# A change to a kernel

A Trainium2 kernel in raw Bass. Each change is traced through the code before it is run; then its result is given, and at the end why.

## The inputs

From the reference program:

~~~python
D_MODEL = 2048
BATCH = 1
SEQ = 256
DEPTH = 1
D_MIX = D_MODEL
POOL_WIDTH = D_MIX // 4
POOL_WINDOWS = (2, 4, 8, 16)
POOL_GROUPS = len(POOL_WINDOWS)
POOL_GROUP_DIM = POOL_WIDTH // POOL_GROUPS
CONV_WIDTH = D_MIX // 4
CONV_HEADS = 4
CONV_K = 3
NSA_WIDTH = D_MIX - POOL_WIDTH - CONV_WIDTH
HEAD_DIM = 128
NSA_HEADS = NSA_WIDTH // HEAD_DIM
NSA_KV_HEADS = 2
NSA_GROUP = NSA_HEADS // NSA_KV_HEADS
KV_DIM = NSA_KV_HEADS * HEAD_DIM
N_BRANCH = 3
CMP_LEN = 32
CMP_STRIDE = 16
CMP_HIDDEN = 256
SEL_LEN = 64
N_SELECT = 16
SEL_FORCE = 1.0e4
WINDOW = 512
WIN_Q_BLOCK = 128
SEL_Q_BLOCK = 32
D_IN = POOL_WIDTH + 3 * CONV_WIDTH + NSA_WIDTH + 6 * KV_DIM + N_BRANCH * NSA_HEADS
N_GROUPS_MOE = 4
EXPERTS_PER_GROUP = 8
N_EXPERTS = N_GROUPS_MOE * EXPERTS_PER_GROUP
D_EXPERT = 256
TOP_K_EXPERTS = 2
EPS = 1e-6
NEG = -1e30
kernel_name = 'hybrid_pool_conv_nsa_hmoe'
_drawn_inputs = setup_inputs
def setup_inputs(seed: int = 0) -> dict:
    key = jax.random.key(seed)
    ks = jax.random.split(key, 24)
    L = DEPTH
    def nrm(k, shape, fan_in):
        return jax.random.normal(k, shape, jnp.float32) * (fan_in ** -0.5)
    def gain(k, shape):
        return 1.0 + 0.05 * jax.random.normal(k, shape, jnp.float32)
    return {
        'x': jax.random.normal(ks[0], (BATCH, SEQ, D_MODEL), jnp.float32),
        'norm1_w': gain(ks[1], (L, D_MODEL)),
        'w_in': nrm(ks[2], (L, D_MODEL, D_IN), D_MODEL),
        'pool_w': nrm(ks[3], (L, POOL_GROUPS, POOL_GROUP_DIM, POOL_GROUP_DIM), POOL_GROUP_DIM),
        'pool_scale': gain(ks[4], (L, POOL_WIDTH)),
        'conv_w': nrm(ks[5], (L, CONV_K, CONV_WIDTH), CONV_K),
        'cmp_pe_k': 0.02 * jax.random.normal(ks[6], (L, CMP_LEN, HEAD_DIM), jnp.float32),
        'cmp_w1_k': nrm(ks[7], (L, CMP_LEN, HEAD_DIM, CMP_HIDDEN), CMP_LEN * HEAD_DIM),
        'cmp_w2_k': nrm(ks[8], (L, CMP_HIDDEN, HEAD_DIM), CMP_HIDDEN),
        'cmp_pe_v': 0.02 * jax.random.normal(ks[9], (L, CMP_LEN, HEAD_DIM), jnp.float32),
        'cmp_w1_v': nrm(ks[10], (L, CMP_LEN, HEAD_DIM, CMP_HIDDEN), CMP_LEN * HEAD_DIM),
        'cmp_w2_v': nrm(ks[11], (L, CMP_HIDDEN, HEAD_DIM), CMP_HIDDEN),
        'q_norm_w': gain(ks[12], (L, HEAD_DIM)),
        'k_norm_w': gain(ks[13], (L, N_BRANCH, HEAD_DIM)),
        'w_out': nrm(ks[14], (L, D_MIX, D_MODEL), D_MIX),
        'norm2_w': gain(ks[15], (L, D_MODEL)),
        'router_grp_w': nrm(ks[16], (L, D_MODEL, N_GROUPS_MOE), D_MODEL),
        'router_grp_b': 0.01 * jax.random.normal(ks[17], (L, N_GROUPS_MOE), jnp.float32),
        'router_exp_w': nrm(ks[18], (L, D_MODEL, N_EXPERTS), D_MODEL),
        'router_exp_b': 0.01 * jax.random.normal(ks[19], (L, N_EXPERTS), jnp.float32),
        'exp_w_gate': nrm(ks[20], (L, N_EXPERTS, D_MODEL, D_EXPERT), D_MODEL),
        'exp_w_up': nrm(ks[21], (L, N_EXPERTS, D_MODEL, D_EXPERT), D_MODEL),
        'exp_w_down': nrm(ks[22], (L, N_EXPERTS, D_EXPERT, D_MODEL), D_EXPERT),
    }
def setup_inputs(seed=0):
    import zlib
    import numpy as np
    out = dict(_drawn_inputs(seed))
    spreads = {}
    factors = {'cmp_pe_k': 7.327,
     'cmp_pe_v': 8.0,
     'q_norm_w': 4.905,
     'k_norm_w': 5.041,
     'router_grp_b': 8.0,
     'router_exp_b': 8.0}
    for name, (base, spread) in spreads.items():
        noise = np.random.default_rng([zlib.crc32(name.encode()), seed]).standard_normal(out[name].shape)
        drawn = base * np.exp(spread * noise) if base else spread * noise
        out[name] = __import__('jax').numpy.asarray(drawn.astype(out[name].dtype))
    for name, factor in factors.items():
        out[name] = (out[name] * factor).astype(out[name].dtype)
    return out
~~~

## The kernel

This version passes the check below. Parts that the changes do not touch are left out, as marked.

~~~python
from contextlib import ExitStack
import numpy as np
import concourse.bass as bass
from concourse import mybir
F32 = mybir.dt.float32
F32R = mybir.dt.float32r
I32 = mybir.dt.int32
ACT = mybir.ActivationFunctionType
ALU = mybir.AluOpType
AX = mybir.AxisListType.X
P = 128
S = 256
TT = S // P
D = 2048
KC = D // P
# ... lines 16 to 22 left out
NGRP, EPG = 4, 8
NEXP = NGRP * EPG
F = 256
EPS = 1e-6
NEG = -1e30
# ... lines 28 to 33 left out
RAW, SPL = 6, 3
N_IN, N_CMP, N_OUT = 36, 8, 16
T_CMP = N_IN
T_OUT = T_CMP + N_CMP
T_MOE = T_OUT + N_OUT
# ... lines 39 to 45 stand in the diff
    ctx = ExitStack()
    with ctx:
        def sem(name):
            return ctx.enter_context(nc.semaphore(name))
        def keep(name, shape, dt=F32):
            return ctx.enter_context(nc.sbuf_tensor(name, shape, dt))
# ... lines 52 to 54 left out
        x1 = keep("x1", [P, TT, D])
        ident = keep("ident", [P, P])
# ... lines 57 to 60 left out
        iota = keep("iota", [P, P])
        zero_r = keep("zero_r", [P, P], F32R)
        edge = keep("edge", [P, 4, 16])
        rows = keep("rows", [N_ROWS, P])
        cols = keep("cols", [P, N_ROWS])
        w2 = keep("w2", [P, 2, 2, HD])
        gates = keep("gates", [P, TT, NGATE])
        rbias = keep("rbias", [P, NGRP + NEXP])
# ... lines 69 to 74 stand in the diff
                return [es.enter_context(nc.sbuf_tensor(*t)) for t in tensors]
        def region(size, *phases):
            got = [phase(*p) for p in phases]
            ctx.enter_context(nc.sbuf_tensor(f"region{region.n}", [P, size // 4], F32))
# ... lines 79 to 92 stand in the diff
            [("kvcT", [P, 4, S], F32), ("pad0", [P, 1024], F32), ("pA", [P, 4, S], F32), ("pB", [P, 4, S], F32),
             ("wg_lo", [P, KC, NGATE], F32R), ("etmp", [P, 4, 16], F32), ("pad1", [P, 2048 - 384 - 64], F32),
# ... lines 95 to 101 stand in the diff
            8192,
            [("qT", [P, NH, S], F32)],
            [("norm2b", [P, D], F32)],
            [("sel", [P, TT, P], F32), ("selT", [P, S], F32R), ("hgate", [P, F], F32), ("hval", [P, F], F32),
             ("hT_hi", [P, 2, P], F32R), ("hT_lo", [P, 2, P], F32R)],
        )
        ((kT, vnat, znat, cT, poolw, hs, hsT, vc, kcn, kcT, smx), (rt, rw36)) = region(
            23040,
            [("kT", [P, 2, NKV, S], F32), ("vnat", [P, TT, 2, NKV * HD], F32),
             ("znat", [P, TT, 512], F32), ("cT", [P, 4, S], F32),
             ("poolw", [P, 4, P], F32), ("hs", [2 * NC_, 2, CH], F32), ("hsT", [P, 4, 2 * NC_], F32),
             ("vc", [NC_, NKV, HD], F32), ("kcn", [2 * NC_, HD], F32), ("kcT", [P, 2 * NC_], F32),
# ... lines 114 to 117 left out
        ps = ctx.enter_context(nc.psum_tensor("ps", [P, 8, 512], F32))
        raw_in = [sem(f"raw_in{i}") for i in range(RAW)]
        hi_ready, lo_ready, tile_used = sem("hi_ready"), sem("lo_ready"), sem("tile_used")
        x_in, norm1_in, small_in, norm2_in = sem("x_in"), sem("norm1_in"), sem("small_in"), sem("norm2_in")
        masks_ready = sem("masks_ready")
        pool_step, dve_step, act_step = sem("pool_step"), sem("dve_step"), sem("act_step")
        xsq_ready, xms_ready, xrt_ready, xn_ready = sem("xsq_ready"), sem("xms_ready"), sem("xrt_ready"), sem("xn_ready")
        xpose_done, xhi_ready, xlo_ready = sem("xpose_done"), sem("xhi_ready"), sem("xlo_ready")
        cols_done, cols_ready = sem("cols_done"), sem("cols_ready")
        znat_ready, post_done, zT_used = sem("znat_ready"), sem("post_done"), sem("zT_used")
        sq_ready, ms_ready, rt_ready = sem("sq_ready"), sem("ms_ready"), sem("rt_ready")
        v_kept, cT_ready, pT_ready, kvcT_ready = sem("v_kept"), sem("cT_ready"), sem("pT_ready"), sem("kvcT_ready")
        pooled_ready, pooly_done, poolhi_ready = sem("pooled_ready"), sem("pooly_done"), sem("poolhi_ready")
        convy_ready, convhi_ready = sem("convy_ready"), sem("convhi_ready")
        wghi_ready, wglo_ready, gate_done, gexp_ready = sem("wghi_ready"), sem("wglo_ready"), sem("gate_done"), sem("gexp_ready")
        blkf_ready, blkhi_ready, blklo_ready = sem("blkf_ready"), sem("blkhi_ready"), sem("blklo_ready")
        hs_ready, hsT_done, hsT_ready = sem("hs_ready"), sem("hsT_done"), sem("hsT_ready")
        kcv_done, kcsq_ready, kcms_ready, kcrt_ready = sem("kcv_done"), sem("kcsq_ready"), sem("kcms_ready"), sem("kcrt_ready")
        kcn_ready, kcT_done, kcT_ready, vc_ready = sem("kcn_ready"), sem("kcT_done"), sem("kcT_ready"), sem("vc_ready")
# ... lines 137 to 146 stand in the diff
        silu_ready, h_ready, hT_done = sem("silu_ready"), sem("h_ready"), sem("hT_done")
        hThi_ready, hTlo_ready, yghi_ready, yglo_ready = sem("hThi_ready"), sem("hTlo_ready"), sem("yghi_ready"), sem("yglo_ready")
        scat_done, scat_added, stored = sem("scat_done"), sem("scat_added"), sem("stored")
        col = lambda k: cols[:, k:k + 1]
        def over(ap, dim, shape):
            return ap.unsqueeze(dim).to_broadcast(shape)
# ... lines 153 to 171 left out
        def _(sp):
            def slot_free(n):
                sp.wait_ge(lo_ready, n - RAW + 1)
            sp.dma_start(x1[:, :, :], x.rearrange("(t p) n -> p t n", p=P)).then_inc(x_in, 16)
            sp.dma_start(norm1b[:, :], norm1_w.partition_broadcast(P)).then_inc(norm1_in, 16)
            for n in range(T_MOE):
# ... lines 178 to 191 left out
                if n == T_OUT + LEAD + RAW:
                    sp.wait_ge(olo_ready, 4)
# ... lines 194 to 204 left out
            def group_loads(q, grp):
                n0 = first_of(q)
# ... lines 207 to 217 left out
            sp.wait_ge(routed, 1)
# ... lines 219 to 222 left out
            for t in range(TT):
                sp.wait_ge(scat_added, 8 * NGRP - 4 * (TT - 1 - t) + 8 * overflow)
                sp.dma_start(out_v[:, t, :], x1[:, t, :]).then_inc(stored, 16)
            sp.wait_ge(stored, 16 * TT)
        @block.gpsimd
        def _(pool):
            steps = [0]
            def step(ins):
                steps[0] += 1
                ins.then_inc(pool_step, 1)
                pool.wait_ge(pool_step, steps[0])
# ... lines 234 to 245 left out
                step(pool.affine_select(out=cmask[:, k, :, :], in_=cmask[:, k, :, :], compare_op=ALU.is_ge,
                                        fill=fill, base=1 - CMP_LEN, pattern=[[P, TT], [-CMP_STRIDE, NC_]],
                                        channel_multiplier=1))
            pool.iota(iota[:, :], pattern=[[1, P]], base=0, channel_multiplier=0,
                      allow_small_or_imprecise_dtypes=True).then_inc(masks_ready, 1)
# ... lines 251 to 260 stand in the diff
                act.dma_start(dst, src).then_inc(small_in, 16)
            load(rows[R_PE:R_PE + 32, :], cmp_pe_k)
            load(rows[R_PE + 32:R_PE + 64, :], cmp_pe_v)
            load(rows[R_CONV:R_PSC, :], conv_w.rearrange("k (j p) -> (k j) p", p=P))
            load(rows[R_PSC:R_QN, :], pool_scale.rearrange("(g p) -> g p", p=P))
            load(rows[R_QN:R_KN, :], q_norm_w.unsqueeze(0))
            load(rows[R_KN:N_ROWS, :], k_norm_w)
            load(edge[:, :, :], pool_edge.partition_broadcast(P))
# ... lines 269 to 276 stand in the diff
            def hi(n, slot=None, rslot=None, count=None):
                slot = n % SPL if slot is None else slot
                rslot = n % RAW if rslot is None else rslot
                act.wait_ge(raw_in[rslot], 16 * (n // RAW + 1) if count is None else count)
                if count is not None or n >= SPL:
                    act.wait_ge(tile_used, n - SPL + 1)
                act.activation(w_hi[:, slot, :], raw[:, rslot, :], ACT.Copy).then_inc(hi_ready, 1)
            act.wait_ge(x_in, 16)
            act.activation(xn[:, 0, :], x1[:, 0, :], ACT.Square, accum_out=st[:, 0:1]).then_inc(xsq_ready, 1)
            act.wait_ge(xms_ready, 1)
            act.activation(st[:, 4:6], st[:, 2:4], ACT.Sqrt).then_inc(xrt_ready, 1)
            hi(0)
            act.wait_ge(cols_done, 1)
            act.activation(cols[:, :], ps[:, 0, 0:N_ROWS], ACT.Copy).then_inc(cols_ready, 1)
            for i in range(8):
                act.wait_ge(xpose_done, i + 1)
                act.activation(xT_hi[:, 2 * i:2 * i + 2, :],
                               ps[:, 4 + i % 4, :].rearrange("p (c t) -> p c t", c=2), ACT.Copy).then_inc(xhi_ready, 1)
            act.wait_ge(small_in, 16 * N_SMALL)
            act.activation(wg_hi[:, :, :], wgt[:, :, :], ACT.Copy).then_inc(wghi_ready, 1)
            n_norm = [0]
            def z_evac(b):
                z = ps[:, 2 * (b % 3):2 * (b % 3) + 2, :]
                act.wait_ge(tile_used, 4 * b + 4)
                if b in (QA, QB, KVS, KVW):
# ... lines 302 to 304 left out
                    act.activation(work[:, :, :].rearrange("p a b -> p (a b)")[:, 0:2 * w].rearrange("p (t n) -> p t n", t=2),
                                   z[:, :, 0:w], ACT.Square).then_inc(sq_ready, 1)
                    n_norm[0] += 1
                    if w == 256:
# ... lines 309 to 311 left out
                        act.activation(znat[:, :, 256:512], z[:, :, 256:512], ACT.Copy).then_inc(znat_ready, 1)
                    act.wait_ge(ms_ready, n_norm[0])
                    act.activation(st[:, 16:16 + w // 64], st[:, 8:8 + w // 64], ACT.Sqrt).then_inc(rt_ready, 1)
# ... lines 315 to 318 left out
                act.activation(znat[:, 0, :], z[:, 0, :], ACT.Copy).then_inc(znat_ready, 1)
# ... lines 320 to 348 left out
            for g in range(4):
                act.activation(mix_hi[:, g, :], ps[:, g // 2, (g % 2) * S:(g % 2) * S + S], ACT.Copy,
                               scale=col(R_PSC + g)).then_inc(poolhi_ready, 1)
# ... lines 352 to 355 left out
            for kv in range(2):
                act.wait_ge(tile_used, T_CMP + 4 * kv + 4)
                act.activation(hs[:, kv, :], ps[0:2 * NC_, 4 + kv, 0:CH], ACT.Silu).then_inc(hs_ready, 1)
            act.wait_ge(hsT_done, 1)
            act.activation(hsT[:, :, :], ps[:, 6, 0:128].rearrange("p (k n) -> p k n", k=4)[:, :, 0:2 * NC_],
                           ACT.Copy).then_inc(hsT_ready, 1)
            act.wait_ge(kcv_done, 1)
            act.activation(kcn[:, :], ps[0:2 * NC_, 7, 0:HD], ACT.Square, accum_out=st[0:2 * NC_, 24:25]).then_inc(kcsq_ready, 1)
            act.wait_ge(kcms_ready, 1)
            act.activation(st[0:2 * NC_, 26:27], st[0:2 * NC_, 25:26], ACT.Sqrt).then_inc(kcrt_ready, 1)
            act.wait_ge(kcT_done, 1)
            act.activation(kcT[:, :], ps[:, 6, 256:256 + 2 * NC_], ACT.Copy, scale=col(R_KN)).then_inc(kcT_ready, 1)
            act.wait_ge(gate_done, 1)
            act.activation(gates[:, :, :], ps[:, 2:4, 0:NGATE], ACT.Exp, scale=-1.0).then_inc(gexp_ready, 1)
            for n in range(T_OUT, T_OUT + LEAD):
                hi(n)
            def exps(j):
# ... lines 373 to 377 left out
                for h in range(G4):
                    s = ps[:, 4, 16 * h:16 * h + n] if kind == 2 else \
                        ps[:, 2 * kind + h // 2, (h % 2) * S:(h % 2) * S + n]
                    act.activation(prob[:, j % 2, h, 0:n], s, ACT.Exp, bias=smx[:, 0, j, h:h + 1],
                                   accum_out=smx[:, 1, j, h:h + 1]).then_inc(exp_ready, 1)
            def pt_evac(j):
# ... lines 384 to 387 left out
                if kind == 2:
                    act.activation(pT_sb[0:NC_, j % 2, 0, :], ps[0:NC_, 5, :], ACT.Copy).then_inc(pt_ready, 1)
                else:
                    act.activation(pT_sb[:, j % 2, 0:tt + 1, :], ps[:, 5:6 + tt, :], ACT.Copy).then_inc(pt_ready, 1)
            def o_hi(u):
                kv, tt = divmod(u, 2)
                act.wait_ge(pv_done, 3 * (u + 1))
                act.activation(mix_hi[:, 8 + G4 * kv:8 + G4 * kv + G4, P * tt:P * tt + P],
                               ps[:, 7, :].rearrange("p (h t) -> p h t", h=G4), ACT.Copy).then_inc(ohi_ready, 1)
            exps(0)
            for j in range(12):
                if j < 11:
                    exps(j + 1)
                if j % 3 == 0 and j:
# ... lines 402 to 421 stand in the diff
                def at(p):
                    hi(first_of(q) + p, slot=p % SPL, rslot=p % RAW, count=160 + 32 * EPG * q + 32 * (p // RAW + 1))
                return at
            def gathered(q, r):
                act.wait_ge(gather_done, 4 * q + r + 1)
                act.activation(xg_hi[:, 4 * r:4 * r + 4, :],
                               ps[:, 5 + r % 2, :].rearrange("p (c t) -> p c t", c=4), ACT.Copy).then_inc(xghi_ready, 1)
            def silu(q, e, last_tile):
                act.wait_ge(tile_used, first_of(q) + last_tile + 1)
                act.activation(hgate[:, :], ps[:, 4, 0:F], ACT.Silu).then_inc(silu_ready, 1)
            def hT_evac(q, e):
                act.wait_ge(hT_done, EPG * q + e + 1)
                act.activation(hT_hi[:, :, :], ps[:, 7, 0:S].rearrange("p (f t) -> p f t", f=2),
                               ACT.Copy).then_inc(hThi_ready, 1)
            def first_expert(q):
                for r in range(4):
                    gathered(q, r)
                for p in range(3, 6):
                    ring_hi(q)(p)
                silu(q, 0, 3)
            def other_experts(q, into_next):
                n0, at = first_of(q), ring_hi(q)
# ... lines 444 to 447 left out
                with act.Fori(2, EPG - 1) as j:
                    for c in range(6):
                        hi(n0 + 6 * j - 2 + c, slot=(1 + c) % SPL, rslot=(4 + c) % RAW,
                           count=160 + 32 * EPG * q + 32 * (j if c < 2 else j + 1))
# ... lines 452 to 493 left out
        def _(dve):
            steps = [0]
            def step(ins):
                steps[0] += 1
                ins.then_inc(dve_step, 1)
                dve.wait_ge(dve_step, steps[0])
            def lo(n, slot=None, rslot=None):
                slot = n % SPL if slot is None else slot
                rslot = n % RAW if rslot is None else rslot
                dve.wait_ge(hi_ready, n + 1)
                dve.tensor_tensor(w_lo[:, slot, :], raw[:, rslot, :], w_hi[:, slot, :].bitcast(F32),
                                  ALU.subtract).then_inc(lo_ready, 1)
# ... lines 506 to 624 left out
            dve.tensor_scalar(kcn[:, :], ps[0:2 * NC_, 7, 0:HD], st[0:2 * NC_, 27:28], None, ALU.mult).then_inc(kcn_ready, 1)
# ... lines 626 to 634 left out
            def mask_max(j):
# ... lines 636 to 644 left out
                dve.tensor_reduce(smx[:, 0, j, :], s, AX, ALU.max, negate=True).then_inc(max_ready, 1)
# ... lines 646 to 659 left out
            def o_lo(u):
# ... lines 661 to 663 left out
                dve.tensor_tensor(mix_lo[:, hs_, P * tt:P * tt + P], ps[:, 7, :].rearrange("p (h t) -> p h t", h=G4),
                                  mix_hi[:, hs_, P * tt:P * tt + P].bitcast(F32), ALU.subtract).then_inc(olo_ready, 1)
            mask_max(0)
            for j in range(12):
                if j < 11:
                    mask_max(j + 1)
                scale_probs(j)
# ... lines 671 to 700 stand in the diff
                if len(dims) == 2:
                    return v.rearrange("p (t a b) -> p t a b", t=TT, a=dims[0])
                return v.rearrange("p (t a) -> p t a", t=TT)
            L = rv(0, 36)
            gmax, lexp = rv(72, 1), rv(80, 4)
            diff = rv(88, 1)
            tie, pg = rv(92, 4), rv(100, 1)
            prod, leg, leg2 = rv(104, 4, 8), rv(168, 8), rv(184, 8)
            m1, m2, E, O1, O2 = rv(200, 1), rv(202, 1), rv(204, 8), rv(220, 8), rv(236, 8)
            wa, wb = rv(252, 1), rv(254, 1)
            cmb = rv(256, 8)
            Gm, rank = rv(272, 5), rv(282, 5)
            cnt_over, tmp4, ov = rt[:, 292:296], rv(296, 4), rt[:, 304:306]
            tied, order8, order4 = rv(306, 1), rt[:, 320:328], rt[:, 328:332]
            tmp8 = rv(332, 8)
# ... lines 716 to 722 stand in the diff
                step(dve.tensor_reduce(top, values, AX, ALU.max))
                step(dve.tensor_tensor(E[:, :, 0:n], values, top.to_broadcast([P, TT, n]), ALU.is_equal))
                step(dve.tensor_tensor(E[:, :, 0:n], E[:, :, 0:n], over(order, 1, [P, TT, n]), ALU.mult))
                step(dve.tensor_reduce(tied, E[:, :, 0:n], AX, ALU.max))
# ... lines 727 to 762 stand in the diff
                dve.tensor_copy(gcol.unsqueeze(2), Gm[:, :, bass.ds(q, 1)]).then_inc(grp_cols, 1)
                dve.tensor_copy(rcol.unsqueeze(2), rank[:, :, bass.ds(q, 1)]).then_inc(grp_cols, 1)
                dve.wait_ge(grp_cols, 2 * q + 2)
                for t in range(TT):
                    ins = dve.tensor_scalar(sel[:, t, :], iota[:, :], rcol[:, t:t + 1], gcol[:, t:t + 1],
                                            ALU.is_equal, ALU.mult)
                ins.then_inc(sel_ready, 1)
            def take_shares(q):
                if not (isinstance(q, int) and q == 0):
                    dve.wait_ge(h_ready, EPG * q)
                dve.wait_ge(share_done, q + 1)
                dve.tensor_copy(shares, ps[:, 7, S:S + EPG]).then_inc(share_ready, 1)
            def take_selT(q):
                dve.wait_ge(selT_done, q + 1)
                dve.tensor_copy(selT[:, :], ps[:, 5, 0:S]).then_inc(selT_ready, 1)
            def gathered(q, r):
                dve.wait_ge(xghi_ready, 4 * q + r + 1)
                dve.tensor_tensor(xg_lo[:, 4 * r:4 * r + 4, :], ps[:, 5 + r % 2, :].rearrange("p (c t) -> p c t", c=4),
                                  xg_hi[:, 4 * r:4 * r + 4, :].bitcast(F32), ALU.subtract).then_inc(xglo_ready, 1)
            def h_mul(q, e):
                dve.wait_ge(silu_ready, EPG * q + e + 1)
                dve.scalar_tensor_tensor(out=hval[:, :], in0=ps[:, 4, F:2 * F], scalar=shares[:, bass.ds(e, 1)],
                                         in1=hgate[:, :], op0=ALU.mult, op1=ALU.mult).then_inc(h_ready, 1)
            def hT_evac(q, e):
                dve.wait_ge(hThi_ready, EPG * q + e + 1)
                dve.tensor_tensor(hT_lo[:, :, :], ps[:, 7, 0:S].rearrange("p (f t) -> p f t", f=2),
                                  hT_hi[:, :, :].bitcast(F32), ALU.subtract).then_inc(hTlo_ready, 1)
            def add_back(q, k):
                t, nb = divmod(k, 4)
                v = x1[:, t, 512 * nb:512 * nb + 512]
                dve.wait_ge(scat_done, 8 * q + k + 1)
# ... lines 794 to 806 stand in the diff
            def other_experts(q, into_next):
                n0, at = first_of(q), ring_lo(q)
                hT_evac(q, 0)
                for p in range(6, 10):
                    at(p)
# ... lines 812 to 839 left out
                for nb in range(4):
                    dve.wait_ge(yghi_ready, 4 * q + nb + 1)
                    dve.tensor_tensor(yg_lo[:, 512 * nb:512 * nb + 512], ps[:, nb, :],
                                      yg_hi[:, 512 * nb:512 * nb + 512].bitcast(F32), ALU.subtract).then_inc(yglo_ready, 1)
                if into_next:
# ... lines 845 to 853 left out
                    take_selT(q + 1)
                    at(53)
                    make_sel(q + 2)
                else:
# ... lines 858 to 864 stand in the diff
            other_experts(NGRP - 1, False)
            overflow = dve.value_load(flags[0:1, 0:1], min_val=0, max_val=1)
            with dve.If(overflow > 0):
                for p in range(LEAD):
                    ring_lo(NGRP)(p)
# ... lines 870 to 872 left out
        def _(pe):
            def used(ins):
                ins.then_inc(tile_used, 1)
# ... lines 876 to 880 left out
            pe.wait_ge(small_in, 16 * N_SMALL)
            pe.transpose(ps[:, 0, 0:N_ROWS], rows[:, :], ident[0:N_ROWS, 0:N_ROWS]).then_inc(cols_done, 1)
# ... lines 883 to 992 left out
            def values(j):
# ... lines 994 to 996 left out
                if kind == 0 and u:
                    pe.wait_ge(olo_ready, u)
# ... lines 999 to 1005 left out
            scores(0)
            scores(1)
            for j in range(12):
                probs_T(j)
# ... lines 1010 to 1015 stand in the diff
                    pe.wait_ge(x1_ready, b - 1)
                for q in range(4):
                    n = T_OUT + 4 * b + q
                    pe.wait_ge(lo_ready, n + 1)
                    r_hi, r_lo = (tile_views(w[:, n % SPL, :], "rows") for w in (w_hi, w_lo))
                    for c in range(4):
                        for t in range(TT):
                            tk = slice(P * t, P * t + P)
# ... lines 1024 to 1047 stand in the diff
            pe.matmul(ps[:, 2, 0:4], upper[:, :], Gm[:, 0, 0:4], start=True, stop=True)
            pe.matmul(ps[:, 3, 0:4], ones[:, :], Gm[:, 0, 0:4], start=True, stop=False)
            pe.matmul(ps[:, 3, 0:4], upper[:, :], Gm[:, 1, 0:4], start=False, stop=True)
            pe.matmul(ps[:, 2, 8:12], ones[:, :], Gm[:, 0, 0:4], start=True, stop=False)
            pe.matmul(ps[:, 2, 8:12], ones[:, :], Gm[:, 1, 0:4], start=False, stop=True).then_inc(rank_done, 1)
            def take_shares(q):
                pe.wait_ge(sel_ready, q + 1)
                for t in range(TT):
                    ins = pe.matmul(ps[:, 7, S:S + EPG], sel[:, t, :], cmb[:, t, :], start=(t == 0), stop=(t == 1))
                ins.then_inc(share_done, 1)
            def gather(q, r):
                if r >= 2:
                    pe.wait_ge(xglo_ready, 4 * q + r - 1)
# ... lines 1061 to 1072 left out
            def scatter(q, k):
# ... lines 1074 to 1078 left out
                row, cs = selT[:, P * t:P * t + P], slice(512 * nb, 512 * nb + 512)
                pe.matmul(ps[:, 5 + k % 2, :], row, yg_hi[:, cs], start=True, stop=False)
                pe.matmul(ps[:, 5 + k % 2, :], row, yg_lo[:, cs], start=False, stop=True).then_inc(scat_done, 1)
            def gate_up(n, place, c4):
                pe.wait_ge(lo_ready, n + 1)
                r_hi, r_lo = (tile_views(w[:, place % SPL, :], "gu") for w in (w_hi, w_lo))
                for c in range(4):
                    ins = split3(ps[:, 4, :], xg_hi[:, 4 * c4 + c, :], xg_lo[:, 4 * c4 + c, :], r_hi[:, :, c, :],
                                 r_lo[:, :, c, :], start=(c4 == 0 and c == 0), stop=(c4 == 3 and c == 3))
                used(ins)
# ... lines 1089 to 1093 left out
            def down(n, place, half):
                pe.wait_ge(lo_ready, n + 1)
                r_hi, r_lo = (tile_views(w[:, place % SPL, :], "down") for w in (w_hi, w_lo))
                for k in range(2):
                    for f in range(2):
                        ins = split3(ps[:, 2 * half + k, :], hT_hi[:, f, :], hT_lo[:, f, :],
                                     r_hi[:, f, 512 * k:512 * k + 512], r_lo[:, f, 512 * k:512 * k + 512],
                                     start=False, stop=False)
# ... lines 1102 to 1116 stand in the diff
                with pe.Fori(1, EPG - 1) as j:
                    base = n0 + 6 * j - 2
                    for c4 in range(4):
                        gate_up(base + c4, 4 + c4, c4)
# ... lines 1121 to 1136 left out
                if into_next:
                    pe.wait_ge(share_ready, q + 2)
# ... lines 1139 to 1143 left out
                if into_next:
                    pe.wait_ge(xglo_ready, 4 * q + 8)
# ... lines 1146 to 1153 left out
                    open_sums()
                    pe.wait_ge(scat_added, 8 * q + 7)
                    transpose_sel()
                    hidden_T(q + 1, 0)
                else:
# ... lines 1159 to 1165 stand in the diff
            other_experts(NGRP - 1, False)
            overflow = pe.value_load(flags[0:1, 0:1], min_val=0, max_val=1)
            with pe.If(overflow > 0):
                first_expert(NGRP)
                other_experts(NGRP, False)
# ... lines 1171 to 1188 left out
~~~

## The check

Each version is built for the chip and then run in the instruction-level simulator with its race detector on. The run must end, and the outputs must be finite and agree with the reference within bounds. A version can fail by a data race, a semaphore race, a deadlock, NaN or inf, wrong values, a read of memory that it has not written, or a refusal by the build. The simulator fills memory that was never written with NaN and refuses most reads of bytes that still belong to an earlier tile.

## Change 1, to the kernel above

~~~diff
--- before.py
+++ after.py
@@ -39,7 +39,7 @@
 PER_GRP = 6 * EPG
 LEAD = SPL
 R_PE, R_CONV, R_PSC, R_QN, R_KN, N_ROWS = 0, 64, 76, 80, 81, 84
-N_SMALL = 15
+N_SMALL = 16
 def layer_kernel(nc, x, norm1_w, w_in, pool_w, pool_scale, conv_w, cmp_pe_k, cmp_w1_k, cmp_w2_k,
                  cmp_pe_v, cmp_w1_v, cmp_w2_v, q_norm_w, k_norm_w, w_out, norm2_w, router_grp_w,
                  router_grp_b, router_exp_w, router_exp_b, exp_w_gate, exp_w_up, exp_w_down, pool_edge, out):
@@ -69,6 +69,7 @@
         st = keep("st", [P, 64])
         rgw = keep("rgw", [P, KC, NGRP])
         rew = keep("rew", [P, KC, NEXP])
+        norm2c = keep("norm2c", [P, KC])
         flags = keep("flags", [1, 2], I32)
         def phase(*tensors):
             with ExitStack() as es:
@@ -79,14 +80,15 @@
             region.n += 1
             return got
         region.n = 0
-        ((xT_hi, xT_lo), (blk_hi, blk_lo, prob, pT_sb), (hn, xg_hi, xg_lo)) = region(
+        ((xT_hi, xT_lo), (blk_hi, blk_lo, prob, pT_sb), (_, x1T, junk), (hn, xg_hi, xg_lo)) = region(
             32768,
             [("xT_hi", [P, KC, S], F32R), ("xT_lo", [P, KC, S], F32R)],
             [("blk_hi", [P, 2, CMP_LEN, 2 * NC_], F32R), ("blk_lo", [P, 2, CMP_LEN, 2 * NC_], F32R),
              ("prob", [P, 2, G4, S], F32), ("pT_sb", [P, 2, TT, G4 * P], F32)],
+            [("pad3", [P, TT * D], F32), ("x1T", [P, 2, 4, S], F32), ("junk", [P, 4, 512], F32)],
             [("hn", [P, TT, D], F32), ("xg_hi", [P, KC, P], F32R), ("xg_lo", [P, KC, P], F32R)],
         )
-        ((xn, norm1b), (kvcT, _, pA, pB, wg_lo, etmp, _, work, wgt, wg_hi), (_, blkf), (mix_hi, mix_lo), (hnT,),
+        ((xn, norm1b), (kvcT, _, pA, pB, wg_lo, etmp, _, work, wgt, wg_hi), (_, blkf), (mix_hi, mix_lo),
          (yg_hi, yg_lo)) = region(
             32768,
             [("xn", [P, TT, D], F32), ("norm1b", [P, D], F32)],
@@ -95,7 +97,6 @@
              ("work", [P, 4, S], F32), ("wgt", [P, KC, NGATE], F32), ("wg_hi", [P, KC, NGATE], F32R)],
             [("pad2", [P, 2048], F32), ("blkf", [P, 2, CMP_LEN, 2 * NC_], F32)],
             [("mix_hi", [P, KC, S], F32R), ("mix_lo", [P, KC, S], F32R)],
-            [("hnT", [P, KC, S], F32)],
             [("yg_hi", [P, D], F32R), ("yg_lo", [P, D], F32R)],
         )
         ((qT,), (norm2b,), (sel, selT, hgate, hval, hT_hi, hT_lo)) = region(
@@ -137,10 +138,12 @@
         score_done, max_ready, exp_ready, prob_ready = sem("score_done"), sem("max_ready"), sem("exp_ready"), sem("prob_ready")
         pt_done, pt_ready, pv_done, ohi_ready, olo_ready = sem("pt_done"), sem("pt_ready"), sem("pv_done"), sem("ohi_ready"), sem("olo_ready")
         x1_ready = sem("x1_ready")
-        ysq_ready, yms_ready, yrt_ready, hn_ready = sem("ysq_ready"), sem("yms_ready"), sem("yrt_ready"), sem("hn_ready")
-        hpose_done, hnTa_ready, hnTv_ready, rw36_ready = sem("hpose_done"), sem("hnTa_ready"), sem("hnTv_ready"), sem("rw36_ready")
+        ysq_ready, yms_ready, yrt_ready = sem("ysq_ready"), sem("yms_ready"), sem("yrt_ready")
+        rstd_ready, x1w_ready, hn_ready = sem("rstd_ready"), sem("x1w_ready"), sem("hn_ready")
+        x1pose_done, x1Ta_ready, x1Tv_ready, rw36_ready = sem("x1pose_done"), sem("x1Ta_ready"), sem("x1Tv_ready"), sem("rw36_ready")
         logit_done, lexp_in, lexp_ready = sem("logit_done"), sem("lexp_in"), sem("lexp_ready")
-        onehot_ready, rank_done, routed = sem("onehot_ready"), sem("rank_done"), sem("routed")
+        onehot_ready, rank_done, rank_kept = sem("onehot_ready"), sem("rank_done"), sem("rank_kept")
+        cmb_ready, routed = sem("cmb_ready"), sem("routed")
         grp_cols, sel_ready, selT_done, selT_ready = sem("grp_cols"), sem("sel_ready"), sem("selT_done"), sem("selT_ready")
         share_done, share_ready = sem("share_done"), sem("share_ready")
         gather_done, xghi_ready, xglo_ready = sem("gather_done"), sem("xghi_ready"), sem("xglo_ready")
@@ -251,10 +254,6 @@
             for i, b in enumerate((KVS, KVW)):
                 pool.wait_ge(znat_ready, 2 * (b + 1))
                 pool.tensor_copy(vnat[:, :, i, :], znat[:, :, 256:512]).then_inc(v_kept, 1)
-            pool.wait_ge(small_in, 16 * N_SMALL)
-            pool.wait_ge(olo_ready, 4)
-            pool.tensor_copy(rw36[:, :, 0:NGRP], rgw[:, :, :]).then_inc(rw36_ready, 1)
-            pool.tensor_copy(rw36[:, :, NGRP:], rew[:, :, :]).then_inc(rw36_ready, 1)
         @block.scalar
         def _(act):
             def load(dst, src):
@@ -269,8 +268,9 @@
             load(w2[:, 0], cmp_w2_k.rearrange("(c p) d -> p c d", p=P))
             load(w2[:, 1], cmp_w2_v.rearrange("(c p) d -> p c d", p=P))
             load(wgt[:, :, :], w_in_v[:, :, GATE_COL:GATE_COL + NGATE])
-            load(rgw[:, :, :], router_grp_w.rearrange("(p c) g -> p c g", c=KC))
-            load(rew[:, :, :], router_exp_w.rearrange("(p c) g -> p c g", c=KC))
+            load(rgw[:, :, :].rearrange("p (b c) g -> p b (c g)", b=4), router_grp_w.rearrange("(b p c) g -> p b (c g)", b=4, c=4))
+            load(rew[:, :, :].rearrange("p (b c) g -> p b (c g)", b=4), router_exp_w.rearrange("(b p c) g -> p b (c g)", b=4, c=4))
+            load(norm2c[:, :].rearrange("p (b c) -> p b c", b=4), norm2_w.rearrange("(b p c) -> p b c", b=4, c=4))
             load(rbias[:, 0:NGRP], router_grp_b.partition_broadcast(P))
             load(rbias[:, NGRP:], router_exp_b.partition_broadcast(P))
             load(poolw[:, :, :], pool_w.rearrange("g c d -> c g d"))
@@ -402,20 +402,34 @@
                     o_hi(j // 3 - 1)
                 pt_evac(j)
             o_hi(3)
+            def squares(b):
+                act.wait_ge(x1_ready, b + 1)
+                if b >= 2:
+                    act.wait_ge(x1Ta_ready, b - 1)
+                for t in range(TT):
+                    ins = act.activation(junk[:, 2 * (b % 2) + t, :], x1[:, t, 512 * b:512 * b + 512], ACT.Square,
+                                         accum_out=st[:, 32 + 4 * t + b:33 + 4 * t + b])
+                return ins
+            def x1T_evac(b):
+                act.wait_ge(x1pose_done, b + 1)
+                act.activation(x1T[:, b % 2, 0:2, :], ps[:, 4, :].rearrange("p (c t) -> p c t", c=2),
+                               ACT.Copy).then_inc(x1Ta_ready, 1)
             for n in range(T_OUT + LEAD, T_MOE + LEAD - 1):
-                if n < T_MOE:
-                    hi(n)
-                else:
-                    hi(n, count=160 + 32)
-            act.wait_ge(x1_ready, 4)
+                hi(n, count=None if n < T_MOE else 160 + 32)
+                b, q = divmod(n - T_OUT - 6, 4)
+                if b >= 0 and q == 0:
+                    squares(b)
+                if b >= 0 and q == 1:
+                    x1T_evac(b)
+            squares(3).then_inc(ysq_ready, 1)
+            x1T_evac(3)
+            act.wait_ge(yms_ready, 1)
+            act.activation(st[:, 46:48], st[:, 44:46], ACT.Sqrt).then_inc(yrt_ready, 1)
+            act.wait_ge(rstd_ready, 1)
+            act.wait_ge(x1w_ready, 4)
+            for t in range(TT):
+                act.activation(hn[:, t, :], hn[:, t, :], ACT.Copy, scale=st[:, 58 + t:59 + t]).then_inc(hn_ready, 1)
             hi(T_MOE + LEAD - 1, count=160 + 32)
-            act.activation(hn[:, 0, :], x1[:, 0, :], ACT.Square, accum_out=st[:, 32:33]).then_inc(ysq_ready, 1)
-            act.wait_ge(yms_ready, 1)
-            act.activation(st[:, 36:38], st[:, 34:36], ACT.Sqrt).then_inc(yrt_ready, 1)
-            for i in range(0, 8, 2):
-                act.wait_ge(hpose_done, i + 1)
-                act.activation(hnT[:, 2 * i:2 * i + 2, :],
-                               ps[:, 4 + i % 4, :].rearrange("p (c t) -> p c t", c=2), ACT.Copy).then_inc(hnTa_ready, 1)
             act.wait_ge(lexp_in, 1)
             act.activation(rt[:, 80:90], rt[:, 80:90], ACT.Exp).then_inc(lexp_ready, 1)
             def ring_hi(q):
@@ -671,30 +685,40 @@
                 if j % 3 == 0 and j:
                     o_lo(j // 3 - 1)
             o_lo(3)
-            for n in range(T_OUT + LEAD, T_MOE + LEAD):
-                if n < T_MOE + LEAD - 1:
-                    lo(n)
-                if (n - T_OUT) % 4 == 1 and n >= T_OUT + 5:
-                    b = (n - T_OUT - 5) // 4
-                    dve.wait_ge(tile_used, T_OUT + 4 * b + 4)
-                    v = x1[:, :, 512 * b:512 * b + 512]
-                    dve.tensor_tensor(v, v, ps[:, 2 * (b % 2):2 * (b % 2) + 2, :], ALU.add).then_inc(x1_ready, 1)
-            dve.wait_ge(x1_ready, 4)
-            step(dve.tensor_tensor_reduce(out=hn[:, 1, :], in0=x1[:, 1, :], in1=x1[:, 1, :], scale=1.0, scalar=0.0,
-                                          op0=ALU.mult, op1=ALU.add, accum_out=st[:, 33:34]))
+            dve.wait_ge(small_in, 16 * N_SMALL)
+            for w, cs in ((rgw, slice(0, NGRP)), (rew, slice(NGRP, NGRP + NEXP))):
+                ins = dve.tensor_tensor(rw36[:, :, cs], w[:, :, :], over(norm2c[:, :], 2, list(w.shape)), ALU.mult)
+            ins.then_inc(rw36_ready, 1)
+            def x1_add(b):
+                dve.wait_ge(tile_used, T_OUT + 4 * b + 4)
+                v = x1[:, :, 512 * b:512 * b + 512]
+                dve.tensor_tensor(v, v, ps[:, 2 * (b % 2):2 * (b % 2) + 2, :], ALU.add).then_inc(x1_ready, 1)
+            def x1_weighted(b):
+                cs = slice(512 * b, 512 * b + 512)
+                dve.wait_ge(x1_ready, b + 1)
+                dve.wait_ge(norm2_in, 16)
+                dve.tensor_tensor(hn[:, :, cs], x1[:, :, cs], over(norm2b[:, cs], 1, [P, TT, 512]), ALU.mult).then_inc(x1w_ready, 1)
+            def x1T_evac(b):
+                dve.wait_ge(x1pose_done, b + 1)
+                dve.tensor_copy(x1T[:, b % 2, 2:4, :], ps[:, 5, :].rearrange("p (c t) -> p c t", c=2)).then_inc(x1Tv_ready, 1)
+            for n in range(T_OUT + LEAD, T_MOE + LEAD - 1):
+                lo(n)
+                b, q = divmod(n - T_OUT - 5, 4)
+                if b >= 0 and q == 0:
+                    x1_add(b)
+                if b >= 0 and q == 1:
+                    x1_weighted(b)
+                if b >= 0 and q == 2:
+                    x1T_evac(b)
+            x1_weighted(3)
             dve.wait_ge(ysq_ready, 1)
-            dve.tensor_scalar(st[:, 34:36], st[:, 32:34], 1.0 / D, EPS, ALU.mult, ALU.add).then_inc(yms_ready, 1)
+            step(dve.tensor_reduce(st[:, 40:42], st[:, 32:40].rearrange("p (t b) -> p t b", t=TT), AX, ALU.add))
+            dve.tensor_scalar(st[:, 44:46], st[:, 40:42], 1.0 / D, EPS, ALU.mult, ALU.add).then_inc(yms_ready, 1)
+            x1T_evac(3)
             dve.wait_ge(yrt_ready, 1)
-            step(dve.reciprocal(st[:, 38:40], st[:, 36:38]))
-            dve.wait_ge(norm2_in, 16)
-            for t in range(TT):
-                dve.scalar_tensor_tensor(out=hn[:, t, :], in0=x1[:, t, :], scalar=st[:, 38 + t:39 + t], in1=norm2b[:, :],
-                                         op0=ALU.mult, op1=ALU.mult).then_inc(hn_ready, 1)
-            lo(T_MOE + LEAD - 1)
-            for i in range(1, 8, 2):
-                dve.wait_ge(hpose_done, i + 1)
-                dve.tensor_copy(hnT[:, 2 * i:2 * i + 2, :],
-                                ps[:, 4 + i % 4, :].rearrange("p (c t) -> p c t", c=2)).then_inc(hnTv_ready, 1)
+            rstd = st[:, 58:60]
+            step(dve.reciprocal(rstd, st[:, 46:48]))
+            dve.sem_inc(rstd_ready, 1)
             def rv(a, *dims):
                 n = TT * int(np.prod(dims))
                 v = rt[:, a:a + n]
@@ -716,7 +740,9 @@
             step(dve.tensor_scalar(order8, iota[:, 0:8], -1.0, 8.0, ALU.mult, ALU.add))
             step(dve.tensor_scalar(order4, iota[:, 0:4], -1.0, 4.0, ALU.mult, ALU.add))
             dve.wait_ge(logit_done, 1)
-            step(dve.tensor_tensor(L, ps[:, 0:2, 0:36], over(rbias[:, :], 1, [P, TT, 36]), ALU.add))
+            for t in range(TT):
+                step(dve.scalar_tensor_tensor(out=L[:, t], in0=ps[:, 6 + t, 0:36], scalar=rstd[:, t:t + 1], in1=rbias[:, :],
+                                              op0=ALU.mult, op1=ALU.add))
             lg = L[:, :, 0:4]
             le = L[:, :, 4:36].rearrange("p t (g e) -> p t g e", g=NGRP)
             def argmax_first(one_hot, values, order, n, top):
@@ -727,36 +753,41 @@
                 step(dve.tensor_tensor(one_hot, E[:, :, 0:n], tied.to_broadcast([P, TT, n]), ALU.is_equal))
             argmax_first(Gm[:, :, 0:4], lg, order4, 4, gmax)
             dve.sem_inc(onehot_ready, 1)
-            step(dve.tensor_tensor(lexp, lg, gmax.to_broadcast([P, TT, 4]), ALU.subtract))
             for t in range(TT):
                 step(dve.tensor_tensor(prod[:, t], le[:, t], over(Gm[:, t, 0:4], 2, [P, 4, 8]), ALU.mult))
             step(dve.tensor_reduce(leg, prod.rearrange("p t g e -> p t e g"), AX, ALU.add))
-            argmax_first(O1, leg, order8, 8, m1)
-            step(dve.scalar_tensor_tensor(out=leg2, in0=O1, scalar=NEG, in1=leg, op0=ALU.mult, op1=ALU.add))
-            argmax_first(O2, leg2, order8, 8, m2)
-            dve.tensor_tensor(diff, m2, m1, ALU.subtract).then_inc(lexp_in, 1)
-            dve.wait_ge(lexp_ready, 1)
-            step(dve.tensor_reduce(pg, lexp, AX, ALU.add))
-            step(dve.tensor_scalar(wa, diff, 1.0, None, ALU.add))
-            step(dve.tensor_tensor(wa, wa, pg, ALU.mult))
-            step(dve.reciprocal(wa, wa))
-            step(dve.tensor_tensor(wb, wa, diff, ALU.mult))
-            step(dve.tensor_tensor(cmb, O1, wa.to_broadcast([P, TT, 8]), ALU.mult))
-            step(dve.tensor_tensor(tmp8, O2, wb.to_broadcast([P, TT, 8]), ALU.mult))
-            step(dve.tensor_tensor(cmb, cmb, tmp8, ALU.add))
             dve.wait_ge(rank_done, 1)
             step(dve.tensor_copy(rank[:, :, 0:4], ps[:, 2:4, 0:4]))
-            step(dve.tensor_scalar(cnt_over, ps[:, 2, 8:12], float(P), None, ALU.is_gt))
-            step(dve.tensor_tensor(tmp4, Gm[:, :, 0:4], over(cnt_over, 1, [P, TT, 4]), ALU.mult))
-            step(dve.tensor_reduce(Gm[:, :, 4:5], tmp4, AX, ALU.add))
-            step(dve.tensor_tensor(tmp4, tmp4, rank[:, :, 0:4], ALU.mult))
-            step(dve.tensor_reduce(rank[:, :, 4:5], tmp4, AX, ALU.add))
-            step(dve.tensor_scalar(rank[:, :, 4:5], rank[:, :, 4:5], -float(P), None, ALU.add))
-            step(dve.tensor_reduce(ov[:, 0:1], cnt_over, AX, ALU.add))
-            step(dve.tensor_tensor(cnt_over, cnt_over, iota[:, 0:4], ALU.mult))
-            step(dve.tensor_reduce(ov[:, 1:2], cnt_over, AX, ALU.add))
-            step(dve.tensor_copy(flags[0:1, :], ov[0:1, :]))
-            dve.sem_inc(routed, 1)
+            def count_tokens():
+                step(dve.tensor_scalar(cnt_over, ps[:, 2, 8:12], float(P), None, ALU.is_gt))
+                dve.sem_inc(rank_kept, 1)
+                step(dve.tensor_tensor(tmp4, Gm[:, :, 0:4], over(cnt_over, 1, [P, TT, 4]), ALU.mult))
+                step(dve.tensor_reduce(Gm[:, :, 4:5], tmp4, AX, ALU.add))
+                step(dve.tensor_tensor(tmp4, tmp4, rank[:, :, 0:4], ALU.mult))
+                step(dve.tensor_reduce(rank[:, :, 4:5], tmp4, AX, ALU.add))
+                step(dve.tensor_scalar(rank[:, :, 4:5], rank[:, :, 4:5], -float(P), None, ALU.add))
+                step(dve.tensor_reduce(ov[:, 0:1], cnt_over, AX, ALU.add))
+                step(dve.tensor_tensor(cnt_over, cnt_over, iota[:, 0:4], ALU.mult))
+                step(dve.tensor_reduce(ov[:, 1:2], cnt_over, AX, ALU.add))
+                step(dve.tensor_copy(flags[0:1, :], ov[0:1, :]))
+                dve.sem_inc(routed, 1)
+            def top_two():
+                argmax_first(O1, leg, order8, 8, m1)
+                step(dve.scalar_tensor_tensor(out=leg2, in0=O1, scalar=NEG, in1=leg, op0=ALU.mult, op1=ALU.add))
+                argmax_first(O2, leg2, order8, 8, m2)
+                step(dve.tensor_tensor(lexp, lg, gmax.to_broadcast([P, TT, 4]), ALU.subtract))
+                dve.tensor_tensor(diff, m2, m1, ALU.subtract).then_inc(lexp_in, 1)
+            def expert_weights():
+                dve.wait_ge(lexp_ready, 1)
+                step(dve.tensor_reduce(pg, lexp, AX, ALU.add))
+                step(dve.tensor_scalar(wa, diff, 1.0, None, ALU.add))
+                step(dve.tensor_tensor(wa, wa, pg, ALU.mult))
+                step(dve.reciprocal(wa, wa))
+                step(dve.tensor_tensor(wb, wa, diff, ALU.mult))
+                step(dve.tensor_tensor(cmb, O1, wa.to_broadcast([P, TT, 8]), ALU.mult))
+                step(dve.tensor_tensor(tmp8, O2, wb.to_broadcast([P, TT, 8]), ALU.mult))
+                step(dve.tensor_tensor(cmb, cmb, tmp8, ALU.add))
+                dve.sem_inc(cmb_ready, 1)
             shares = rt[:, 408:416]
             def make_sel(q):
                 gcol, rcol = rt[:, 400:402], rt[:, 402:404]
@@ -794,13 +825,16 @@
                 dve.tensor_tensor(v, v, ps[:, 5 + k % 2, :], ALU.add).then_inc(scat_added, 1)
             def ring_lo(q):
                 return lambda p: lo(first_of(q) + p, p % SPL, p % RAW)
-            def first_expert(q):
-                take_shares(q)
+            def first_expert(q, between=((),) * 4):
+                at = ring_lo(q)
                 for r in range(4):
+                    for work_ in between[r]:
+                        work_()
                     gathered(q, r)
-                at = ring_lo(q)
                 at(3)
                 at(4)
+                take_shares(q)
+                dve.wait_ge(share_ready, q + 1)
                 h_mul(q, 0)
                 take_selT(q)
                 at(5)
@@ -858,7 +892,7 @@
                     for k in range(8):
                         add_back(q, k)
             make_sel(0)
-            first_expert(0)
+            first_expert(0, between=((top_two,), (count_tokens,), (lambda: lo(T_MOE + LEAD - 1),), (expert_weights,)))
             make_sel(1)
             with dve.Fori(0, NGRP - 1) as q:
                 other_experts(q, True)
@@ -1010,6 +1044,25 @@
                 if j < 10:
                     scores(j + 2)
                 values(j)
+            def x1_transposed(b):
+                pe.wait_ge(x1_ready, b + 1)
+                if b:
+                    pe.wait_ge(x1Ta_ready, b)
+                    pe.wait_ge(x1Tv_ready, b)
+                for c in range(4):
+                    for t in range(TT):
+                        ins = pe.transpose(ps[:, 4 + c // 2, (c % 2) * S + t * P:(c % 2) * S + t * P + P],
+                                           x1[:, t, 512 * b + c:512 * b + 512:4], ident[:, :])
+                ins.then_inc(x1pose_done, 1)
+            def logits(b):
+                pe.wait_ge(x1Ta_ready, b + 1)
+                pe.wait_ge(x1Tv_ready, b + 1)
+                pe.wait_ge(rw36_ready, 1)
+                for t in range(TT):
+                    for c in range(4):
+                        ins = pe.matmul(ps[:, 6 + t, 0:NGRP + NEXP], x1T[:, b % 2, c, P * t:P * t + P], rw36[:, 4 * b + c, :],
+                                        start=(b == 0 and c == 0), stop=(b == 3 and c == 3))
+                return ins
             pe.wait_ge(olo_ready, 4)
             for b in range(4):
                 if b >= 2:
@@ -1024,24 +1077,12 @@
                             ins = split3(ps[:, 2 * (b % 2) + t, :], mix_hi[:, 4 * q + c, tk], mix_lo[:, 4 * q + c, tk],
                                          r_hi[:, c, :], r_lo[:, c, :], start=(q == 0 and c == 0), stop=(q == 3 and c == 3))
                     used(ins)
-            pe.wait_ge(hn_ready, 2)
-            pe.wait_ge(x1_ready, 4)
-            for i in range(8):
-                if i >= 4:
-                    pe.wait_ge(hnTv_ready if i % 2 else hnTa_ready, (i - 4) // 2 + 1)
-                for k in range(2):
-                    for t in range(TT):
-                        ins = pe.transpose(ps[:, 4 + i % 4, k * S + t * P:k * S + t * P + P],
-                                           hn[:, t, 2 * i + k::KC], ident[:, :])
-                ins.then_inc(hpose_done, 1)
-            pe.wait_ge(hnTa_ready, 4)
-            pe.wait_ge(hnTv_ready, 4)
-            pe.wait_ge(rw36_ready, 2)
-            for t in range(TT):
-                for c in range(KC):
-                    ins = pe.matmul(ps[:, t, 0:NGRP + NEXP], hnT[:, c, P * t:P * t + P], rw36[:, c, :],
-                                    start=(c == 0), stop=(c == KC - 1))
-            ins.then_inc(logit_done, 1)
+                    if b and q == 0:
+                        x1_transposed(b - 1)
+                    if b and q == 1:
+                        logits(b - 1)
+            x1_transposed(3)
+            logits(3).then_inc(logit_done, 1)
             Gm = rt[:, 272:282].rearrange("p (t g) -> p t g", t=TT)
             cmb = rt[:, 256:272].rearrange("p (t e) -> p t e", t=TT)
             pe.wait_ge(onehot_ready, 1)
@@ -1102,15 +1143,17 @@
                 used(ins)
             def first_expert(q):
                 n0 = first_of(q)
-                take_shares(q)
+                pe.wait_ge(sel_ready, q + 1)
                 for r in range(4):
                     gather(q, r)
-                pe.wait_ge(xglo_ready, 4 * q + 4)
+                for c4 in range(4):
+                    pe.wait_ge(xglo_ready, 4 * q + c4 + 1)
+                    gate_up(n0 + c4, c4, c4)
+                pe.wait_ge(rank_kept, 1)
                 open_sums()
                 transpose_sel()
-                pe.wait_ge(share_ready, q + 1)
-                for c4 in range(4):
-                    gate_up(n0 + c4, c4, c4)
+                pe.wait_ge(cmb_ready, 1)
+                take_shares(q)
                 hidden_T(q, 0)
             def other_experts(q, into_next):
                 n0 = first_of(q)
@@ -1159,7 +1202,7 @@
                     for k in range(8):
                         scatter(q, k)
                     pe.wait_ge(scat_added, 8 * q + 8)
-            pe.wait_ge(routed, 1)
+            pe.wait_ge(hn_ready, 2)
             first_expert(0)
             with pe.Fori(0, NGRP - 1) as q:
                 other_experts(q, True)
~~~

### Trace

1. The hunks, in order.
   - `N_SMALL` goes from 15 to 16. `norm2c` [P,16] is new.
   - Region 1 gains a phase `pad3`, `x1T`, `junk`; region 2 loses `hnT`.
   - Semaphores: `hn*` transposes are renamed `x1*`; `rstd_ready`, `x1w_ready`, `rank_kept` and `cmb_ready` are new.
   - Pool loses the `rw36` copies.
   - ACT loads change the row order of `rgw` and `rew` and add `norm2c`.
   - ACT gets `squares`, `x1T_evac` (bank 4) and the in-place scaling of `hn`.
   - DVE builds `rw36`, `x1_weighted` and `x1T_evac` (bank 5), and scales logits from banks 6 and 7.
   - Routing is split into `top_two`, `count_tokens` and `expert_weights`, placed between the `gathered` calls.
   - PE interleaves transposes and logits with the output projection, reorders `first_expert`, and swaps the `routed` wait for `hn_ready`.

2. Count of small loads: pe 2, conv, psc, qn, kn, edge make 7; w2 twice 9; wgt 10; rgw, rew 12; rbias twice 14; poolw 15. `norm2c` is the sixteenth, so 16*16 = 256 is reached and means all have landed.

3. Region 1 bytes: pad3 is 2*2048*4 = 16384, x1T 2*4*256*4 = 8192, junk 4*512*4 = 8192, total 32768, exact. `pad3` covers `hn`; x1T lies on `xg_hi`, junk on `xg_lo`. Phase counts match the unpacking: four and five. The SBUF growth is 64 bytes.

4. Do the new tenants overwrite live attention data? hn, x1T and junk lie on blk, prob and pT_sb. The first `hn` write waits `x1_ready` 1, which follows `tile_used` T_OUT+4; PE issues those matmuls after `values(11)`, and the Trainium skill's TensorE page says matmuls complete in program order. ACT's junk writes wait `x1_ready` too. `rw36` lies on kT's area and the start of vnat's: DVE writes it after `o_lo(3)`, ordered behind the last PV group, whose PE predecessors include all scores and the earlier PV matmuls. It closes.

5. Feature order. `x1[:, t, 512*b+c:512*b+512:4]` puts d = 512b+4p+c on partition p. `"(b p c) g -> p b (c g)"` with b=4, c=4 puts router row 512b+4p+c at chunk 4b+c, and `norm2c` follows it. Bank 4+c//2, columns (c%2)*256 go to x1T slots 0:2 (ACT) and 2:4 (DVE). `rw36[:, 4*b+c, :]` meets chunk c. The algebra rstd*(x1·(norm2·W)) + bias is the old logit up to rounding.

6. Interleaved projection, block 0. DVE runs `x1_add(0)` after lo(T_OUT+5), needing `tile_used` T_OUT+4. ACT's hi(T_OUT+6) needs the same count, then `squares(0)` waits `x1_ready` 1. PE uses tile T_OUT+4, then `x1_transposed(0)`. ACT hi(T_OUT+7) needs T_OUT+5, given; `x1T_evac(0)` follows. DVE does lo(T_OUT+6), `x1_weighted(0)`, lo(T_OUT+7), `x1T_evac(0)`. PE uses tile T_OUT+5 (lo already given) and then `logits(0)`. No cycle.

7. Could `norm2_in` block DVE at T_OUT+6? The SP branch at n = T_OUT+9 waits `olo_ready` 4 and its slot needs only `lo_ready` T_OUT+4. The DMA line itself is left out, but that condition is the release of qT; printed lines show no cycle.

8. Middle and last trips. Block 2: x1_add at +13, squares at +14, ACT evac +15, DVE evac +15; `squares(2)` waits `x1Ta_ready` 1, already issued. Block 3: x1_add at +17, the last loop trip; squares(3), x1_weighted(3) and both evacs are in the tail. ACT's `hi(T_MOE+1)` needs `tile_used` T_OUT+15, which comes without block 3's evac. x1T slot 0 is rewritten for b=2 after `x1pose_done` 3, and `logits(0)` precedes those transposes on PE. Banks 4 and 5 are guarded by `x1Ta_ready` and `x1Tv_ready` b.

9. PSUM groups. Logits stay open in banks 6 and 7 across b, while projection uses 0-3 and transposes 4-5, so no other start clears those banks' bits. Their earlier users ended by `olo_ready` 4. The skill's PSUM page makes the zero region one bank, so this closes.

10. Norm chain. Columns 32+4t+b fill 32:40; DVE reduces to 40:42, then 44:46, ACT 46:48, DVE 58:60. `ysq_ready` comes from the last ACTIVATE on a strict FIFO queue. DVE issues yms before its evac(3); ACT does evac(3) before sqrt, and PE's transposed(3) needs only x1_ready 4 and third evacs. `hn` scaling waits `rstd_ready` and `x1w_ready` 4; PE waits `hn_ready` 2 before gathering.

11. Does the routing hang? PE: logits(3), rank matmuls after `onehot_ready`, then `sel_ready` 1. DVE: `make_sel(0)` needs columns 0 of Gm and rank, both stepped. `top_two` gives `lexp_in`; ACT takes the exponent before its first `gathered`, so xghi 1 follows. `count_tokens` runs before xglo 2; lo(62) before xglo 3; ACT's hi(62) needed `tile_used` 60, given. `expert_weights` needs `lexp_ready`, already given.

12. PE then runs gate_up 0..3: tile 62 needs that lo; tile 63 needs DVE `at(3)`, whose hi waits `tile_used` 61 from gate_up 0. `at(4)` needs 62. PE goes on to `rank_kept`, sums, transposes, `cmb_ready`, shares. DVE takes shares, waits `share_ready`, then h_mul after silu (`tile_used` 64). `at(5)` follows. No cycle.

13. Bank conflicts here. The rank matmuls write 2 and 3 after x1_ready 4; `count_tokens` reads bank 2, and `open_sums` waits `rank_kept`. Gathers use 5 and 6 after sel_ready, which follows the DVE reads of 5, 6 and 7. ACT's read of bank 4 precedes logits(3), so gate_up is safe. Shares in bank 7 are copied before h_mul; the wait inside `hidden_T` is left out, but it transposes hval, which h_mul makes.

14. The removed `routed` wait on PE: `flags` is written and stepped before `gathered(0,1)` increments `xglo_ready` to 2, which PE waits past. Reads of Gm[4] come later on DVE. norm2b's bytes become sel and hgate, among others: sel is written on DVE after its reads and the `step` waits behind them, and ACT's hgate follows its `x1w_ready` 4 wait.

15. The overflow pass: `rank_kept` 1 and `cmb_ready` 1 stay satisfied, `between` defaults to empty, and `take_shares` waits `h_ready` 32. New operands are legal: `scalar_tensor_tensor` has one PSUM input, and Pool touches none.

16. Forecast: a pass. The riskiest new access is x1T's double buffer against PE's logits, closed by `act.wait_ge(x1pose_done, b + 1)` with PE order. What remains is the left-out SP and `hidden_T` lines and a rare routing near-tie.

Verdict before the run: it passes the check (chance of passing: 83 in 100).

### Result

The version passed the check.

## Why change 1 passed

A near version failed with a data race:

~~~text
RaceCondition: Single-core race (core 0)
READ(rt) without proper synchronization with prior op WRITE(rt) which is DVE instruction #299, but this READ is only synchronized with DVE instructions through #297.
Prior Instruction I-2083 : DVE TensorCopy wait:S[share_done]>=1 out=[dt.float32@rt_set+408:[[640, 128], [1, 8]]] in=[dt.float32@ps_set+3840:[[4096, 128], [1, 8]]]  update:S[share_ready]++1
[cut]
~~~

From that version to this one:

~~~diff
--- before.py
+++ after.py
@@ -835,4 +835,5 @@
                 at(4)
                 take_shares(q)
+                dve.wait_ge(share_ready, q + 1)
                 h_mul(q, 0)
                 take_selT(q)
~~~

The easiest place to break is the moved `take_shares(q)`. Its `dve.tensor_copy(shares, ps[:, 7, S:S + EPG])` writes `rt` at column 408, and the next Vector instruction, `h_mul(q, 0)`, reads `shares[:, bass.ds(e, 1)]` as its pointer scalar. The added `dve.wait_ge(share_ready, q + 1)` orders the two.

The near version lacks exactly that line. Its message names the write: a TensorCopy to `rt_set+408` that waits on `share_done` and increments `share_ready`. The later read was synchronised only through DVE #297, while the write is #299. The part of the message shown does not name the reader, but in the printed code only `h_mul` reads `shares`. Its wait on `silu_ready` reaches back through `gate_up` to `at(3)`, two Vector instructions before the copy, which fits #297.

Before the change, PE waited `share_ready` before `gate_up`, so `tile_used` and then `silu_ready` carried the order to `h_mul`. Now `gate_up` comes before `take_shares`, so `silu_ready` says nothing about the copy, and `h_mul`'s own wait is not enough.

The message reports the missing synchronisation, and the Trainium skill's VectorE page gives the rule: program order and the DRAIN do not make a same-engine read-after-write safe, and a [P,1] scalar operand can be read stale. The next call, `take_selT`, reads PSUM and writes `selT`; it does not touch `shares`.

On a chip. No chip run of this version is shown, and a pass in the simulator leaves that open.

The trace in hindsight. Step 12 came closest: "DVE takes shares, waits `share_ready`, then h_mul" names the closing line, but only in a search for cycles. Step 13 says shares "are copied before h_mul", which is issue order, and never states the read-after-write hazard or that `silu_ready` stopped covering it. Step 16 named the double buffer of `x1T` as the riskiest access instead. Step 7 rested on the left-out SP DMA line and step 13 on the left-out wait in `hidden_T`; the pass settles both for the simulator.

To carry over. When a producer on VectorE is moved past a point that used to carry its completion round through another engine, check that the consumer, even the next instruction on VectorE, still stands behind a wait that covers the producer (here on `share_ready`, which the producer increments) or an explicit drain.
